# A change to a kernel

A Trainium2 kernel in raw Bass for eight cores. Each change is traced through the code before it is run; then its result is given, and at the end why.

## The reference

~~~python
import math
import jax, jax.numpy as jnp
from jax import lax
import numpy as np
D_MODEL = 2048
BATCH = 8
SEQ = 2048
DEPTH = 1
GRID_W = 64
CTX_LEN = 256
HEAD_DIM = 128
N_HEADS = 8
N_KV_HEADS = 2
Q_PER_KV = N_HEADS // N_KV_HEADS
ATTN_W = N_HEADS * HEAD_DIM
KV_W = N_KV_HEADS * HEAD_DIM
POOL_WINDOWS = (2, 4, 8, 16)
N_POOL_GROUPS = len(POOL_WINDOWS)
POOL_W = D_MODEL // 2
POOL_GROUP_W = POOL_W // N_POOL_GROUPS
MIX_W = POOL_W + ATTN_W
PROJ_W = POOL_W + ATTN_W + 2 * KV_W
D_FF = ((8 * D_MODEL // 3 + 255) // 256) * 256
ROPE_THETA = 10000.0
AXIS_ROT = HEAD_DIM // 2
Q_BLOCK = 128
EPS = 1e-6
N_MOD = 6
kernel_name = "hybrid_pool_gqa_dit_block"
def _rmsnorm(x, g):
    xf = x.astype(jnp.float32)
    y = xf * lax.rsqrt(jnp.mean(xf * xf, axis=-1, keepdims=True) + EPS)
    return (y * g.astype(jnp.float32)).astype(x.dtype)
def _split_proj(p):
    pool = p[..., :POOL_W]
    q = p[..., POOL_W:POOL_W + ATTN_W]
    k = p[..., POOL_W + ATTN_W:POOL_W + ATTN_W + KV_W]
    v = p[..., POOL_W + ATTN_W + KV_W:]
    return pool, q, k, v
def _heads_q(q):
    B, T, _ = q.shape
    return q.reshape(B, T, N_KV_HEADS, Q_PER_KV, HEAD_DIM)
def _heads_kv(k):
    B, T, _ = k.shape
    return k.reshape(B, T, N_KV_HEADS, HEAD_DIM)
def _axial_angles(T):
    n_rows = T // GRID_W
    rows = jnp.repeat(jnp.arange(n_rows, dtype=jnp.float32), GRID_W)
    cols = jnp.tile(jnp.arange(GRID_W, dtype=jnp.float32), n_rows)
    freqs = ROPE_THETA ** (-jnp.arange(0, AXIS_ROT, 2, dtype=jnp.float32) / AXIS_ROT)
    ang = jnp.concatenate([rows[:, None] * freqs, cols[:, None] * freqs], axis=-1)
    return jnp.cos(ang), jnp.sin(ang)
def _rope_2d(x, cos, sin):
    extra = x.ndim - 3
    cos = cos.reshape(cos.shape[0], *([1] * extra), cos.shape[-1])
    sin = sin.reshape(sin.shape[0], *([1] * extra), sin.shape[-1])
    xf = x.astype(jnp.float32).reshape(*x.shape[:-1], HEAD_DIM // 2, 2)
    x1, x2 = xf[..., 0], xf[..., 1]
    out = jnp.stack([x1 * cos - x2 * sin, x1 * sin + x2 * cos], axis=-1)
    return out.reshape(x.shape).astype(x.dtype)
def _attend(q, k, v):
    B, T = q.shape[0], q.shape[1]
    nb = T // Q_BLOCK
    scale = 1.0 / math.sqrt(HEAD_DIM)
    qb = q.reshape(B, nb, Q_BLOCK, N_KV_HEADS, Q_PER_KV, HEAD_DIM).transpose(1, 0, 2, 3, 4, 5)
    def one_block(q_blk):
        s = jnp.einsum('bqkgd,bskd->bkgqs', q_blk, k,
                       preferred_element_type=jnp.float32) * scale
        p = jax.nn.softmax(s, axis=-1).astype(v.dtype)
        return jnp.einsum('bkgqs,bskd->bqkgd', p, v)
    o = lax.map(one_block, qb)
    return o.transpose(1, 0, 2, 3, 4, 5).reshape(B, T, ATTN_W)
def _pool_mixer(u, w_grp, scale):
    B, T, _ = u.shape
    uf = u.astype(jnp.float32).reshape(B, T, N_POOL_GROUPS, POOL_GROUP_W)
    cs = jnp.concatenate([jnp.zeros_like(uf[:, :1]), jnp.cumsum(uf, axis=1)], axis=1)
    t = jnp.arange(T)[:, None]
    half = jnp.array(POOL_WINDOWS, dtype=jnp.int32)[None, :] // 2
    lo = jnp.clip(t - half, 0, T)
    hi = jnp.clip(t + half, 0, T)
    gi = jnp.arange(N_POOL_GROUPS)[None, :]
    win_mean = (cs[:, hi, gi] - cs[:, lo, gi]) / (hi - lo).astype(jnp.float32)[None, :, :, None]
    pooled = (win_mean - uf).astype(u.dtype)
    mixed = jnp.einsum('btgc,gcd->btgd', pooled, w_grp).reshape(B, T, POOL_W)
    return mixed * scale
def _swiglu(h, w_gate, w_up, w_down):
    return (jax.nn.silu(h @ w_gate) * (h @ w_up)) @ w_down
def setup_inputs(seed: int = 0) -> dict:
    key = jax.random.key(seed)
    ks = jax.random.split(key, 18)
    f32 = jnp.float32
    def nrm(k, shape, fan_in, mult=1.0):
        return jax.random.normal(k, shape, f32) * (mult * fan_in ** -0.5)
    return {
        "x": jax.random.normal(ks[0], (BATCH, SEQ, D_MODEL), f32),
        "c": jax.random.normal(ks[1], (BATCH, D_MODEL), f32),
        "ctx": jax.random.normal(ks[2], (BATCH, CTX_LEN, D_MODEL), f32),
        "c_ctx": jax.random.normal(ks[3], (D_MODEL,), f32),
        "w_ada": nrm(ks[4], (DEPTH, D_MODEL, N_MOD * D_MODEL), D_MODEL, 0.5),
        "b_ada": 0.02 * jax.random.normal(ks[5], (DEPTH, N_MOD * D_MODEL), f32),
        "norm_mix": 1.0 + 0.05 * jax.random.normal(ks[6], (DEPTH, D_MODEL), f32),
        "norm_ffn": 1.0 + 0.05 * jax.random.normal(ks[7], (DEPTH, D_MODEL), f32),
        "w_in": nrm(ks[8], (DEPTH, D_MODEL, PROJ_W), D_MODEL),
        "pool_w": nrm(ks[9], (DEPTH, N_POOL_GROUPS, POOL_GROUP_W, POOL_GROUP_W), POOL_GROUP_W),
        "pool_scale": 1.0 + 0.1 * jax.random.normal(ks[10], (DEPTH, POOL_W), f32),
        "q_norm": 1.0 + 0.05 * jax.random.normal(ks[11], (DEPTH, HEAD_DIM), f32),
        "k_norm": 1.0 + 0.05 * jax.random.normal(ks[12], (DEPTH, HEAD_DIM), f32),
        "w_out": nrm(ks[13], (DEPTH, MIX_W, D_MODEL), MIX_W),
        "w_gate": nrm(ks[14], (DEPTH, D_MODEL, D_FF), D_MODEL),
        "w_up": nrm(ks[15], (DEPTH, D_MODEL, D_FF), D_MODEL),
        "w_down": nrm(ks[16], (DEPTH, D_FF, D_MODEL), D_FF),
        "final_norm": 1.0 + 0.05 * jax.random.normal(ks[17], (D_MODEL,), f32),
    }
def reference(x, c, ctx, c_ctx, w_ada, b_ada, norm_mix, norm_ffn, w_in, pool_w,
              pool_scale, q_norm, k_norm, w_out, w_gate, w_up, w_down, final_norm):
    T = x.shape[1]
    cos, sin = _axial_angles(T)
    for layer in range(DEPTH):
        mod_lat = jax.nn.silu(c) @ w_ada[layer] + b_ada[layer]
        mod_ctx = jax.nn.silu(c_ctx) @ w_ada[layer] + b_ada[layer]
        sh_m, sc_m, g_m, sh_f, sc_f, g_f = jnp.split(mod_lat, N_MOD, axis=-1)
        csh_m, csc_m, cg_m, csh_f, csc_f, cg_f = jnp.split(mod_ctx, N_MOD, axis=-1)
        last = layer == DEPTH - 1
        hc = _rmsnorm(ctx, norm_mix[layer]) * (1.0 + csc_m) + csh_m
        if last:
            kv_c = hc @ w_in[layer][:, POOL_W + ATTN_W:]
            k_c, v_c = kv_c[..., :KV_W], kv_c[..., KV_W:]
        else:
            p_c, q_c, k_c, v_c = _split_proj(hc @ w_in[layer])
        k_c = _rmsnorm(_heads_kv(k_c), k_norm[layer])
        v_c = _heads_kv(v_c)
        hx = _rmsnorm(x, norm_mix[layer]) * (1.0 + sc_m[:, None]) + sh_m[:, None]
        p_x, q_x, k_x, v_x = _split_proj(hx @ w_in[layer])
        q_x = _rope_2d(_rmsnorm(_heads_q(q_x), q_norm[layer]), cos, sin)
        k_x = _rope_2d(_rmsnorm(_heads_kv(k_x), k_norm[layer]), cos, sin)
        k_all = jnp.concatenate([k_c, k_x], axis=1)
        v_all = jnp.concatenate([v_c, _heads_kv(v_x)], axis=1)
        attn_x = _attend(q_x, k_all, v_all)
        pool_x = _pool_mixer(p_x, pool_w[layer], pool_scale[layer])
        mix_x = jnp.concatenate([pool_x, attn_x], axis=-1) @ w_out[layer]
        if not last:
            q_c = _rmsnorm(_heads_q(q_c), q_norm[layer])
            attn_c = _attend(q_c, k_c, v_c)
            pool_c = _pool_mixer(p_c, pool_w[layer], pool_scale[layer])
            ctx = ctx + cg_m * (jnp.concatenate([pool_c, attn_c], axis=-1) @ w_out[layer])
            hfc = _rmsnorm(ctx, norm_ffn[layer]) * (1.0 + csc_f) + csh_f
            ctx = ctx + cg_f * _swiglu(hfc, w_gate[layer], w_up[layer], w_down[layer])
        x = x + g_m[:, None] * mix_x
        hf = _rmsnorm(x, norm_ffn[layer]) * (1.0 + sc_f[:, None]) + sh_f[:, None]
        x = x + g_f[:, None] * _swiglu(hf, w_gate[layer], w_up[layer], w_down[layer])
    return _rmsnorm(x, final_norm)
~~~

## The kernel

This version passes the check below. Parts that the changes do not touch are left out, as marked.

~~~python
import contextlib
import math
import numpy as np
import concourse.bass as bass
import concourse.mybir as mybir
from concourse.bass_utils import run_bass_kernel_spmd
F32 = mybir.dt.float32
BF16 = mybir.dt.bfloat16
AF = mybir.ActivationFunctionType
ALU = mybir.AluOpType
AX = mybir.AxisListType
T = 2048
D = 2048
CTX = 256
DFF = 5632
NF = 44
EPS = 1e-6
POOL_WINDOWS = (2, 4, 8, 16)
ENGS = ("pe", "act", "dve", "pool", "sp")
GRAIN = 256
class Sched:
    def __init__(self):
        self.prog = {e: [] for e in ENGS}
        self.cnt = {}
        self.lastw = {}
        self.readers = {}
        self.seen = {e: {} for e in ENGS}
    @staticmethod
    def _flat(keys):
        out = []
        for k in keys:
            if isinstance(k, list):
                out.extend(k)
            else:
                out.append(k)
        return out
    def _collect(self, eng, reads, writes):
        toks = {}
        def add(k, v):
            if toks.get(k, 0) < v:
                toks[k] = v
        for r in reads:
            t = self.lastw.get(r)
            if t is not None:
                add(*t)
            if isinstance(r, tuple) and r[0] == "ps":
                for k, v in self.readers.get(r, {}).items():
                    if k != eng:
# ... lines 49 to 56 left out
    def _emit_waits(self, eng, toks, skip_self):
        for k in sorted(toks):
            v = toks[k]
            if k == eng and skip_self:
                continue
            if self.seen[eng].get(k, 0) >= v:
                continue
            self.seen[eng][k] = v
            self.prog[eng].append(("wait", k, v))
    def _record(self, tok, reads, writes):
        k, v = tok
        for r in reads:
            d = self.readers.setdefault(r, {})
            if d.get(k, 0) < v:
                d[k] = v
        for w in writes:
            self.lastw[w] = tok
            self.readers[w] = {}
    def op(self, eng, fns, reads=(), writes=()):
        if callable(fns):
            fns = [fns]
        reads, writes = self._flat(reads), self._flat(writes)
        toks = self._collect(eng, reads, writes)
        self._emit_waits(eng, toks, skip_self=(eng == "pe"))
        self.cnt[eng] = self.cnt.get(eng, 0) + 1
        tok = (eng, self.cnt[eng])
        self.prog[eng].append(("op", fns, eng, 1))
        self._record(tok, reads, writes)
        return tok
    def dma(self, queue, out, in_, group, reads=(), writes=(), slow=False):
        reads, writes = self._flat(reads), self._flat(writes)
        toks = self._collect(queue, reads, writes)
        if self.cnt.get(group, 0) > 0:
            toks[group] = self.cnt[group]
        self._emit_waits(queue, toks, skip_self=False)
        self.cnt[group] = self.cnt.get(group, 0) + 16
        tok = (group, self.cnt[group])
        self.prog[queue].append(("op", [lambda e, o=out, i=in_: e.dma_start(out=o, in_=i, allow_slow_non_contiguous=True) if slow else e.dma_start(out=o, in_=i)], group, 16))
        self._record(tok, reads, writes)
        return tok
    def final_wait(self, eng, groups):
        toks = {g: self.cnt[g] for g in groups if self.cnt.get(g, 0) > 0}
        self._emit_waits(eng, toks, skip_self=False)
    def generate(self, nc):
        keys = [k for k, v in self.cnt.items() if v > 0]
        with contextlib.ExitStack() as st:
            sems = {k: st.enter_context(nc.semaphore("s_" + str(k))) for k in keys}
            block = st.enter_context(nc.Block())
            def run(engname):
                def body(e):
                    for item in self.prog[engname]:
                        if item[0] == "wait":
                            e.wait_ge(sems[item[1]], item[2])
                        else:
                            _, fns, semk, inc = item
                            ins = None
                            for f in fns:
                                ins = f(e)
                            ins.then_inc(sems[semk], inc)
                return body
            block.tensor(run("pe"))
            block.scalar(run("act"))
            block.vector(run("dve"))
            block.gpsimd(run("pool"))
            block.sync(run("sp"))
class Buf:
    def __init__(self, arena, width, off, shape, dt):
# ... lines 124 to 126 left out
        for d in shape[1:]:
            nb *= d
        assert off % 4 == 0 and nb % 4 == 0 and off + nb <= width * 4, (off, shape)
        self.nb = nb
        self.end = off + nb
        a = arena[:, off // 4:(off + nb) // 4]
        if dt != F32:
            a = a.bitcast(dt)
        if len(shape) == 3:
            a = a.rearrange("p (a b) -> p a b", a=shape[1])
        elif len(shape) == 4:
            a = a.rearrange("p (a b c) -> p a b c", a=shape[1], b=shape[2])
        self.ap = a
    def k(self, *sel):
        dims = self.shape[1:]
        sel = list(sel) + [None] * (len(dims) - len(sel))
        runs = [(0, 1)]
        for d, s in zip(dims, sel):
            lo, hi = (0, d) if s is None else ((s, s + 1) if isinstance(s, int) else s)
            if (lo, hi) == (0, d):
                runs = [(b * d, n * d) for b, n in runs]
            else:
                runs = [((b + i) * d + lo, hi - lo) for b, n in runs for i in range(n)]
        out = set()
        for b, n in runs:
            a0 = self.off + b * self.esz
            a1 = a0 + n * self.esz
            out.update(range(a0 // GRAIN, (a1 - 1) // GRAIN + 1))
        return sorted(out)
def build_program():
    nc = bass.Bass("TRN2", target_bir_lowering=False)
    def din(name, shape):
        return nc.dram_tensor(name, list(shape), F32, kind="ExternalInput").ap()
    x_d = din("x", [T, D])
    ctx_d = din("ctx", [CTX, D])
    cc_d = din("cc", [128, 2, 16])
    wada_d = din("wada", [8, 128, 16, 512])
    wadat_d = din("wadat", [64, 128, D])
    bcol_d = din("bcol", [128, 96])
    vecs_d = din("vecs", [128, 40])
    gqk_d = din("gqk", [2, 128])
    fn_d = din("fn", [D])
    win_d = din("win", [5, 128, 16, 512])
    pw_d = din("pw", [128, 4, 2, 256])
    wo_d = din("wo", [8, 128, 4096])
    wgu_d = din("wgu", [NF, 128, 4096])
    wd_d = din("wd", [16, 128, 11 * 512])
    cmat_d = din("cmat", [128, 21, 128])
    rope_d = din("rope", [128, 2, 16, 64])
    pfix_d = din("pfix", [128, 4, 2, 8])
    crow_d = din("crow", [D])
    grow_d = nc.dram_tensor("grow", [2, 128, 16], F32, kind="Internal").ap()
    out_d = nc.dram_tensor("out", [T, D], F32, kind="ExternalOutput").ap()
    s = Sched()
    with contextlib.ExitStack() as st:
        ARENA_W = 53200
        arena = st.enter_context(nc.sbuf_tensor("arena", [128, ARENA_W], F32))
        P = [st.enter_context(nc.psum_tensor("ps%d" % i, [128, 1024], F32)) for i in range(4)]
        def buf(off, shape, dt):
            return Buf(arena, ARENA_W, off, shape, dt)
        def bank(b):
            return P[b // 2][:, (b % 2) * 512:(b % 2) * 512 + 512]
        def bank_bf(b, n):
            return bank(b).bitcast(BF16)[:, 0:n * 128].rearrange("p (a b) -> p a b", a=n)
        def ps(b):
            return ("ps", b)
        O_QT, O_CP, O_GB, O_SM, O_OV = 0, 32768, 65536, 90112, 93696
        QT = buf(O_QT, [128, 8, T], BF16)
        CP = buf(O_CP, [128, 8, T], BF16)
        GB = buf(O_GB, [128, 3, D], F32)
        small = {"o": O_SM}
        def sm(shape, dt):
            b = buf(small["o"], shape, dt)
            small["o"] += b.nb
            assert small["o"] <= O_OV
            return b.ap
# ... lines 203 to 208 left out
        sc2 = sm([128, 16, 2], BF16)
        cc = sm([128, 2, 16], F32)
        stat = sm([128, 64], F32)
        pfix = sm([128, 4, 2, 8], F32)
# ... lines 213 to 217 left out
        def cat(j):
            return (CP, j) if j < 8 else (QT, j - 8)
        def cat_ap(j, c0, c1):
            b_, jj = cat(j)
            return b_.ap[:, jj, c0:c1]
        def cat_k(j, c0, c1):
            b_, jj = cat(j)
            return b_.k(jj, (c0, c1))
        HX = [buf(O_OV + g * 16384, [128, 16, 512], BF16) for g in range(4)]
        U = [buf(O_OV + 65536 + i * 16384, [128, 16, 512], BF16) for i in range(2)]
        kT = buf(O_OV + 98304, [128, 2, T + CTX], BF16)
        V = buf(O_OV + 107520, [128, 18, 2, 130], BF16)
        gS = buf(O_OV + 116992, [128, 2, 128], F32)
        assert V.end <= gS.off and gS.end <= ARENA_W * 4
        wring = [buf(O_CP + i * 16384, [128, 16, 512], BF16) for i in range(2)]
        xt = [buf(O_QT + i * 8192, [128, D], F32) for i in range(2)] + [buf(O_GB + 8192 + i * 8192, [128, D], F32) for i in range(2)]
# ... lines 234 to 245 left out
        wt = [buf(HX[0].off + i * 8192, [128, D], F32) for i in range(3)]
        crow = buf(HX[0].off + 24576, [128, D], F32)
        o = HX[2].off
        bands = buf(o, [128, 20, 128], BF16); o += 5120
# ... lines 250 to 252 left out
        pooled = [buf(o + i * 2048, [128, 2, 512], BF16) for i in range(2)]; o += 4096
        E = [buf(o + i * 2048, [128, 1024], BF16) for i in range(4)]; o += 8192
        osb = [buf(o + i * 1024, [128, 512], BF16) for i in range(2)]; o += 2048
        assert o <= HX[3].end
        x1 = buf(O_OV, [128, 8, D], F32)
        o = x1.end
        ring = [buf(o + i * 11264, [128, 5632], BF16) for i in range(2)]; o += 22528
        sg = [buf(o + i * 2048, [128, 512], F32) for i in range(2)]; o += 4096
        tmp3 = [buf(o + i * 2048, [128, 512], F32) for i in range(2)]; o += 4096
        actT = buf(o, [128, 11, 1024], BF16)
        xn3 = [buf(o + 4096 + i * 4096, [128, D], BF16) for i in range(4)]; o += 22528
        assert o <= ARENA_W * 4, o
        s.dma("sp", cc, cc_d, "g_cc", writes=["cc"])
        s.dma("sp", bcol, bcol_d, "g_sm0", writes=["bcol"])
        s.dma("sp", vecs, vecs_d, "g_sm1", writes=["vecs"])
        s.dma("pool", ident, cmat_d[:, 0, :], "g_id", writes=["ident"])
        s.op("act", lambda e: e.activation(out=sc2[:, :, 0], in_=cc[:, 0, :], func=AF.Silu), reads=["cc"], writes=["sc2a"])
        s.op("act", lambda e: e.activation(out=sc2[:, :, 1], in_=cc[:, 1, :], func=AF.Silu), reads=["cc"], writes=["sc2b"])
        def wada_mods(ch, slot, b):
            part = ch // 4
            base = part * 16 + (ch % 4) * 4
            modps = bank(b)[:, 0:128].rearrange("p (a b) -> p a b", b=2)
            def piece(blk):
                s.op("pe", [lambda e, kc=kc: e.matmul(modps[:, base + blk, :], lhsT=slot.ap[:, kc, blk * 128:(blk + 1) * 128], rhs=sc2[:, kc, :],
                                                      start=(kc == 0), stop=(kc == 15)) for kc in range(16)],
                     reads=[slot.k(), "sc2a", "sc2b"], writes=[ps(b)])
                if blk == 3:
                    s.op("dve", lambda e: e.tensor_tensor(out=modsb[:, base:base + 4, :], in0=modps[:, base:base + 4, :],
                                                          in1=bcol[:, base:base + 4].unsqueeze(2).to_broadcast([128, 4, 2]), op=ALU.add),
                         reads=[ps(b), "bcol"], writes=["mod%d" % part, ("mod", ch)])
            return [lambda blk=blk: piece(blk) for blk in range(4)]
        def win_load(n, sl, after=()):
            s.dma("pool", wring[sl].ap, win_d[n], "g_w%d" % sl, reads=after, writes=[wring[sl].k()])
        def wada_load(ch, dst, group, after=()):
            s.dma("pool", dst.ap, wada_d[ch], group, reads=after, writes=[dst.k()])
        def row_src(k):
            return x_d[k * 128:(k + 1) * 128, :] if k < 16 else ctx_d[(k - 16) * 128:(k - 15) * 128, :]
        def xt_of(k):
            return xt[k % 4] if k < 16 else xt[k - 14]
        def xn_of(k):
            return xn[k % 8] if k < 16 else xn[k - 10]
        def x_load(k, after=()):
            t_ = xt_of(k)
            s.dma("pool", t_.ap, row_src(k), "g_x%d" % xt.index(t_), reads=after, writes=[t_.k()])
        def x_rows(k):
            t_, n_ = xt_of(k), xn_of(k)
            sl = k % 4
            ss, rs = xst[:, sl:sl + 1], xst[:, 4 + sl:5 + sl]
            s.op("act", lambda e: e.activation(out=n_.ap, in_=t_.ap, func=AF.Square, accum_out=ss), reads=[t_.k()], writes=[n_.k(), ("ss", sl)])
            s.op("act", lambda e: e.activation(out=ss, in_=ss, func=AF.Sqrt, scale=1.0 / D, bias=EPS), reads=[("ss", sl)], writes=[("ss", sl)])
            s.op("dve", lambda e: e.reciprocal(out=rs, in_=ss), reads=[("ss", sl)], writes=[("rs", sl)])
            s.op("dve", lambda e: e.tensor_scalar(out=n_.ap, in0=t_.ap, scalar1=rs, scalar2=None, op0=ALU.mult), reads=[t_.k(), ("rs", sl)], writes=[n_.k(), ("row", k)])
        tcnt = {"i": 0}
        def x_turn(g, jp):
            nt = 4 if g < 4 else 2
            b = 4 + tcnt["i"] % 3
            W = nt * 128
# ... lines 310 to 323 left out
            else:
                s.op("act", lambda e: e.activation(out=dst, in_=src, func=AF.Copy), reads=[ps(b)], writes=[dk])
            tcnt["i"] += 1
        def scale_win(slot, kcs):
            for kc in kcs:
                s.op("dve", lambda e, kc=kc: e.tensor_scalar(out=slot.ap[:, kc, :], in0=slot.ap[:, kc, :], scalar1=ABv[:, 0, kc:kc + 1], scalar2=None, op0=ALU.mult),
                     reads=[slot.k(kc), ("AB0", kc // 4)], writes=[slot.k(kc)])
        def modulate(g):
            a = 0 if g < 4 else 1
            for j in range(16):
                h_ = HX[g] if g < 4 else hxc
                v, vk = h_.ap[:, j, :], h_.k(j)
                s.op("dve", lambda e, j=j, v=v: e.tensor_scalar(out=v, in0=v, scalar1=ABv[:, a, j:j + 1], scalar2=modsb[:, j, a:a + 1], op0=ALU.mult, op1=ALU.add),
                     reads=[vk, ("AB%d" % a, j // 4), ("mod", j // 4)], writes=[vk])
        def inproj(slot, t, b, kcs=range(16), ctx=False):
            src, t = (hxc, t) if ctx else (HX[t // 4], t % 4)
            s.op("pe", [lambda e, kc=kc: e.matmul(bank(b), lhsT=src.ap[:, kc, t * 128:(t + 1) * 128], rhs=slot.ap[:, kc, :], start=(kc == 0), stop=(kc == 15)) for kc in kcs],
                 reads=[slot.k((kcs[0], kcs[-1] + 1)), src.k((kcs[0], kcs[-1] + 1), (t * 128, (t + 1) * 128))], writes=[ps(b)])
        def u_out(n, t, b):
            u_ = U[n]
            if t % 2:
                s.op("dve", lambda e: e.tensor_copy(out=u_.ap[:, t, :], in_=bank(b)), reads=[ps(b)], writes=[u_.k(t)])
            else:
                s.op("act", lambda e: e.activation(out=u_.ap[:, t, :], in_=bank(b), func=AF.Copy), reads=[ps(b)], writes=[u_.k(t)])
        ascale = [wring[1], HX[2], HX[3], ashift[0]]
        for k in range(4):
            x_load(k)
        wada_load(4, ascale[0], "g_a0")
        s.dma("sp", gqk[:, 0, :], gqk_d[0].partition_broadcast(128), "g_sm0", writes=["gq"])
        s.dma("sp", gqk[:, 1, :], gqk_d[1].partition_broadcast(128), "g_sm1", writes=["gk"])
        s.dma("sp", pfix, pfix_d, "g_pfix", writes=["pfix"])
        for k in range(4):
            x_rows(k)
            x_load(k + 4)
        win_load(0, 0)
        for c in range(1, 4):
            wada_load(4 + c, ascale[c], "g_a%d" % c)
        for jp in range(8):
            x_turn(0, jp)
        for k in range(4, 8):
            x_rows(k)
            x_load(k + 4)
        KT = 7
        for c in range(4):
            for piece in wada_mods(4 + c, ascale[c], 7):
                piece()
            for a in range(2):
                s.op("dve", lambda e, a=a, c=c: e.scalar_tensor_tensor(out=ABv[:, a, 4 * c:4 * c + 4], in0=modsb[:, 16 + 4 * c:20 + 4 * c, a], scalar=1.0, in1=vecs[:, 4 * c:4 * c + 4],
                                                                       op0=ALU.add, op1=ALU.mult),
                     reads=[("mod", 4 + c), "vecs"], writes=[("AB%d" % a, c)])
# ... lines 374 to 387 left out
        def shift_chunk(c):
            for piece in wada_mods(c, ashift[c % 2], 7):
                piece()
# ... lines 391 to 395 left out
        for t in range(KT, 16):
# ... lines 397 to 412 left out
            if t == 9:
                for k in (16, 17):
                    x_load(k)
                s.dma("pool", rope.ap, rope_d, "g_rope", writes=[rope.k()])
                wada_load(0, ashift[0], "g_a3")
            if t == 12:
# ... lines 419 to 455 left out
        def g_tables(n):
            kind, t, _ = items[n]
            a = 0 if kind == "q" else 1
            tb = tabs[n % 4]
            cv = rope.ap[:, 0, t, :].unsqueeze(2).to_broadcast([128, 64, 2])
            sv = rope.ap[:, 1, t, :].unsqueeze(2).to_broadcast([128, 64, 2])
            gv = gqk[:, a, :].rearrange("p (i t) -> p i t", t=2)
            gs = gS.ap[:, a, :].rearrange("p (i t) -> p i t", t=2)
            s.op("pool", lambda e: e.tensor_tensor(out=tb.ap[:, 0, :].rearrange("p (i t) -> p i t", t=2), in0=gv, in1=cv, op=ALU.mult),
                 reads=["gq" if a == 0 else "gk", rope.k()], writes=[tb.k(0)])
            s.op("pool", lambda e: e.tensor_tensor(out=tb.ap[:, 1, :].rearrange("p (i t) -> p i t", t=2), in0=gs, in1=sv, op=ALU.mult),
                 reads=[("gS", a, 0), ("gS", a, 1), rope.k()], writes=[tb.k(1)])
        def nh_of(n):
            return 4 if items[n][0] == "q" else 2
        def st_mm(n):
            kind, t, wn = items[n]
            inproj(wring[slots[wn]], t, (n + 4) % 6, ctx=(kind == "c"))
            if kind in "qk":
                g_tables(n)
        def st_square(n):
            kind, t, wn = items[n]
            b = (n + 4) % 6
            W = nh_of(n) * 128
            s.op("act", lambda e: e.activation(out=junk.ap[:, 0:W], in_=bank(b)[:, 0:W], func=AF.Square), reads=[ps(b)], writes=[junk.k((0, W))])
        def st_reduce(n):
            nh = nh_of(n)
            ss = sqs[n % 3][:, 0:nh]
            s.op("dve", lambda e: e.tensor_reduce(out=ss, in_=junk.ap[:, 0:nh * 128].rearrange("p (h d) -> p h d", h=nh), axis=AX.X, op=ALU.add),
                 reads=[junk.k((0, nh * 128))], writes=[("sqs", n % 3)])
            s.op("act", lambda e: e.activation(out=ss, in_=ss, func=AF.Sqrt, scale=1.0 / 128, bias=EPS), reads=[("sqs", n % 3)], writes=[("sqs", n % 3)])
        def st_scale(n):
            kind, t, wn = items[n]
            nh, b = nh_of(n), (n + 4) % 6
            ss, rq = sqs[n % 3][:, 0:nh], rqs[n % 3][:, 0:nh]
            if kind in "kc":
                kt = t if kind == "c" else 2 + t
                s.op("act", lambda e: e.activation(out=V.ap[:, kt, :, 0:128], in_=bank(b)[:, 256:512].rearrange("p (g d) -> p g d", g=2), func=AF.Copy),
                     reads=[ps(b)], writes=[V.k(kt)])
            s.op("dve", lambda e: e.reciprocal(out=rq, in_=ss), reads=[("sqs", n % 3)], writes=[("rqs", n % 3)])
            s.op("act", [lambda e, h=h: e.activation(out=qn[n % 2].ap[:, h * 128:(h + 1) * 128], in_=bank(b)[:, h * 128:(h + 1) * 128], func=AF.Copy, scale=rq[:, h:h + 1])
                         for h in range(nh)],
                 reads=[ps(b), ("rqs", n % 3)], writes=[qn[n % 2].k()])
        def st_rope(n, part):
            kind, t, wn = items[n]
            nh = nh_of(n)
            W = nh * 128
            q_, tb = qn[n % 2], tabs[n % 4]
            q3 = q_.ap[:, 0:W].rearrange("p (h d) -> p h d", h=nh)
            q4 = q_.ap[:, 0:W].rearrange("p (h i t) -> p h i t", h=nh, t=2)
            r_ = qr[n % 2]
            if kind == "c":
                if part == 0:
                    s.op("dve", lambda e: e.tensor_tensor(out=r_.ap[:, 0:W].rearrange("p (h d) -> p h d", h=nh), in0=q3, in1=gqk[:, 1, :].unsqueeze(1).to_broadcast([128, nh, 128]), op=ALU.mult),
                         reads=[q_.k(), "gk"], writes=[r_.k()])
                return
            if part == 0:
                s.op("dve", lambda e: e.tensor_tensor(out=t1.ap[:, 0:W].rearrange("p (h d) -> p h d", h=nh), in0=q3, in1=tb.ap[:, 0, :].unsqueeze(1).to_broadcast([128, nh, 128]), op=ALU.mult),
                     reads=[q_.k(), tb.k(0)], writes=[t1.k()])
            elif part == 1:
                s.op("dve", lambda e: e.tensor_tensor(out=t2.ap[:, 0:W].rearrange("p (h i t) -> p h i t", h=nh, t=2), in0=q4[:, :, :, ::-1],
                                                      in1=tb.ap[:, 1, :].rearrange("p (i t) -> p i t", t=2).unsqueeze(1).to_broadcast([128, nh, 64, 2]), op=ALU.mult),
                     reads=[q_.k(), tb.k(1)], writes=[t2.k()])
            else:
                s.op("dve", lambda e: e.tensor_tensor(out=r_.ap[:, 0:W], in0=t1.ap[:, 0:W], in1=t2.ap[:, 0:W], op=ALU.add),
                     reads=[t1.k(), t2.k()], writes=[r_.k()])
        def st_turn(n):
            b = 6 + n % 2
            pT = bank_bf(b, nh_of(n))
            s.op("pe", [lambda e, h=h: e.transpose(out=pT[:, h, :], in_=qr[n % 2].ap[:, h * 128:(h + 1) * 128], identity=ident) for h in range(nh_of(n))],
                 reads=[qr[n % 2].k(), "ident"], writes=[ps(b)])
        def st_out(n):
            kind, t, wn = items[n]
            b = 6 + n % 2
            if kind == "q":
                h0 = (wn - 2) * 4
                dst, dk = QT.ap[:, h0:h0 + 4, t * 128:(t + 1) * 128], QT.k((h0, h0 + 4), (t * 128, (t + 1) * 128))
            else:
                c = t * 128 if kind == "c" else CTX + t * 128
                dst, dk = kT.ap[:, :, c:c + 128], kT.k(None, (c, c + 128))
            pT = bank_bf(b, nh_of(n))
            s.op("act", lambda e: e.activation(out=dst, in_=pT, func=AF.Copy), reads=[ps(b)], writes=[dk])
        def wt_load(blk):
            if blk < 64:
                s.dma("sp", wt[blk % 3].ap, wadat_d[blk], "g_wt%d" % (blk % 3), writes=[wt[blk % 3].k()])
        def wt_sum(blk):
            w_ = wt[blk % 3]
            s.op("dve", lambda e: e.scalar_tensor_tensor(out=w_.ap, in0=w_.ap, scalar=1.0, in1=crow.ap, op0=ALU.mult, op1=ALU.mult, accum_out=modf[:, blk:blk + 1]),
                 reads=[w_.k(), crow.k()], writes=[w_.k(), ("mf", blk)])
            wt_load(blk + 3)
            if blk % 16 == 15:
                q = blk // 16
                mv = modf[:, 16 * q:16 * q + 16]
                s.op("dve", lambda e: e.tensor_tensor(out=mv, in0=mv, in1=bcol[:, 32 + 16 * q:48 + 16 * q], op=ALU.add),
                     reads=[("mf", i) for i in range(16 * q, 16 * q + 16)] + ["bcol"], writes=[("mfp", q)])
                if q in (0, 3):
                    gi = q // 3
                    s.dma("pool", grow_d[gi], mv, "g_gr", reads=[("mfp", q)], writes=[("grow", gi)])
                    s.dma("pool", GB.ap[:, 2, :], grow_d[gi].rearrange("p b -> (p b)").partition_broadcast(128), "g_gb", reads=[("grow", gi)], writes=[GB.k(2)])
                    s.op("pool", lambda e: e.tensor_copy(out=GB.ap[:, gi, :].rearrange("q (b p) -> q b p", b=16), in_=GB.ap[:, 2, :].rearrange("q (p b) -> q b p", b=16)),
                         reads=[GB.k(2)], writes=[GB.k(gi)])
        def pool_pieces(idx):
            g, i = idx // 4, idx % 4
            w = POOL_WINDOWS[g]
            pl = pooled[idx % 2]
            Ug = U[g // 2]
            def window(kc, b):
                c0 = (g % 2) * 256 + kc * 128
                fns, rk = [], []
                for tb in range(4):
                    tblk = 4 * i + tb
                    lst = [(tblk, 3 if tblk == 0 else (4 if tblk == 15 else 0))]
                    if tblk > 0:
                        lst.append((tblk - 1, 1))
                    if tblk < 15:
                        lst.append((tblk + 1, 2))
                    for li, (sb_, bt) in enumerate(lst):
                        rk += Ug.k(sb_, (c0, c0 + 128))
                        fns.append(lambda e, tb=tb, sb_=sb_, bt=bt, li=li, nl=len(lst):
                                   e.matmul(bank(b)[:, tb * 128:(tb + 1) * 128], lhsT=Ug.ap[:, sb_, c0:c0 + 128], rhs=bands.ap[:, g * 5 + bt, :], start=(li == 0), stop=(li == nl - 1)))
                s.op("pe", fns, reads=[rk, bands.k()], writes=[ps(b)])
                s.op("dve", lambda e: e.tensor_scalar(out=pl.ap[:, kc, :], in0=bank(b), scalar1=1.0 / w, scalar2=None, op0=ALU.mult), reads=[ps(b)], writes=[pl.k(kc)])
                if i in (0, 3):
                    lo, e_ = (0, 0) if i == 0 else (504, 1)
                    s.op("dve", lambda e: e.tensor_tensor(out=pl.ap[:, kc, lo:lo + 8], in0=bank(b)[:, lo:lo + 8], in1=pfix[:, g, e_, :], op=ALU.mult),
                         reads=[ps(b), "pfix"], writes=[pl.k(kc)])
            def mix(dc, b):
                c = g * 2 + dc
                s.op("pe", [lambda e, kc=kc: e.matmul(bank(b), lhsT=poolw.ap[:, g, kc, dc * 128:(dc + 1) * 128], rhs=pl.ap[:, kc, :], start=(kc == 0), stop=(kc == 1)) for kc in range(2)],
                     reads=[poolw.k(g), pl.k()], writes=[ps(b)])
                s.op("dve", lambda e: e.tensor_scalar(out=CP.ap[:, c, i * 512:(i + 1) * 512], in0=bank(b), scalar1=vecs[:, 32 + c:33 + c], scalar2=None, op0=ALU.mult),
                     reads=[ps(b), "vecs"], writes=[CP.k(c, (i * 512, (i + 1) * 512))])
            return [lambda: window(0, 6), lambda: window(1, 6), lambda: mix(0, 6), lambda: mix(1, 6)]
        units = [(i, h) for i in range(4) for h in range(8)]
        steps = [(u, pr) for u in range(32) for pr in range(9)]
        ot = P[2][:].rearrange("p (a c) -> p a c", a=2)
        def emit_qk(si):
            u, pr = steps[si]
            i, h = units[u]
            pp = si % 2
            s.op("pe", [lambda e, c=c: e.matmul(P[pp][:, c * 512:(c + 1) * 512], lhsT=kT.ap[:, h // 4, (2 * pr + c) * 128:(2 * pr + c + 1) * 128],
                                                rhs=QT.ap[:, h, i * 512:(i + 1) * 512], start=True, stop=True) for c in range(2)],
                 reads=[kT.k(h // 4, (2 * pr * 128, (2 * pr + 2) * 128)), QT.k(h, (i * 512, (i + 1) * 512))], writes=[ps(2 * pp), ps(2 * pp + 1)])
            s.op("act", lambda e: e.activation(out=E[si % 4].ap, in_=P[pp][:], func=AF.Exp), reads=[ps(2 * pp), ps(2 * pp + 1)], writes=[E[si % 4].k()])
        def emit_pv(si):
            u, pr = steps[si]
            i, h = units[u]
            g = h // 4
            Eb = E[si % 4]
            fns = []
            for c in range(2):
                ch = 2 * pr + c
                for qb in range(4):
                    fns.append(lambda e, c=c, ch=ch, qb=qb: e.matmul(bank(4 + qb // 2)[:, (qb % 2) * 129:(qb % 2) * 129 + 129],
                                                                     lhsT=Eb.ap[:, c * 512 + qb * 128:c * 512 + (qb + 1) * 128], rhs=V.ap[:, ch, g, 0:129],
                                                                     start=(ch == 0 and qb % 2 == 0), stop=(ch == 17), skip_group_check=True))
            s.op("pe", fns, reads=[Eb.k(), V.k((2 * pr, 2 * pr + 2))], writes=[ps(4), ps(5)])
            if pr == 8:
                r_, ob = rD[u % 2], osb[u % 2]
                s.op("dve", lambda e: e.reciprocal(out=r_.rearrange("p (a b) -> p a b", a=2), in_=ot[:, :, 128:258:129]), reads=[ps(4), ps(5)], writes=[("rD", u % 2)])
                s.op("dve", lambda e: e.tensor_tensor(out=ob.ap.rearrange("p (a b c) -> p a b c", a=2, b=2), in0=ot[:, :, 0:258].rearrange("p a (b c) -> p a b c", b=2)[:, :, :, 0:128],
                                                      in1=r_.rearrange("p (a b) -> p a b", a=2).unsqueeze(3).to_broadcast([128, 2, 2, 128]), op=ALU.mult),
                     reads=[ps(4), ps(5), ("rD", u % 2)], writes=[ob.k()])
        def emit_ot(u):
            i, h = units[u]
            ob = osb[u % 2]
            pT = bank_bf(7, 4)
            s.op("pe", [lambda e, qb=qb: e.transpose(out=pT[:, qb, :], in_=ob.ap[:, qb * 128:(qb + 1) * 128], identity=ident) for qb in range(4)],
                 reads=[ob.k(), "ident"], writes=[ps(7)])
            s.op("dve", lambda e: e.tensor_copy(out=QT.ap[:, h, i * 512:(i + 1) * 512], in_=bank(7).bitcast(BF16)[:, 0:512]), reads=[ps(7)], writes=[QT.k(h, (i * 512, (i + 1) * 512))])
        fill = {}
        for u in range(0, 32, 2):
            for at, f in zip((1, 6, 10, 15), pool_pieces(u // 2)):
                fill[u * 9 + at] = f
        at_si = {"i": -1}
        wn = {"i": 0}
        def attention_step():
            si = at_si["i"]
            at_si["i"] += 1
            if si + 1 < len(steps):
                emit_qk(si + 1)
            if si in fill:
                fill[si]()
            if si >= 1:
                emit_pv(si - 1)
            if si >= 9 and si < len(steps) and steps[si][1] == 4:
                emit_ot(steps[si][0] - 1)
            if 0 <= si < len(steps) and steps[si][1] in ((2, 4, 7) if steps[si][0] % 2 else (2, 4)) and wn["i"] < 64:
                wt_sum(wn["i"])
                wn["i"] += 1
        NI = len(items)
        for n in range(NI + 4):
            def has(m):
                return 0 <= m < NI
            if has(n):
                st_mm(n)
                if n == 17:
                    win_load(3, 0)
                if n == NI - 7:
                    s.dma("sp", crow.ap, crow_d.partition_broadcast(128), "g_sm0", writes=[crow.k()])
                    for blk in range(3):
                        wt_load(blk)
                if n == NI - 1:
                    s.op("act", lambda e: e.activation(out=crow.ap, in_=crow.ap, func=AF.Silu), reads=[crow.k()], writes=[crow.k()])
                if n == NI - 3:
                    s.dma("pool", poolw.ap, pw_d, "g_pw", writes=[poolw.k()])
                    s.dma("pool", bands.ap, cmat_d[:, 1:21, :], "g_bands", writes=[bands.k()])
            if has(n - 1):
                st_square(n - 1)
            if has(n - 4):
                st_out(n - 4)
            if has(n - 2):
                st_rope(n - 2, 0)
            if has(n - 1):
                st_reduce(n - 1)
            if has(n - 2):
                st_rope(n - 2, 1)
            if has(n - 1):
                st_scale(n - 1)
            if has(n - 2):
                st_rope(n - 2, 2)
            if has(n - 3):
                st_turn(n - 3)
            if n >= NI:
                attention_step()
        while at_si["i"] <= len(steps):
            attention_step()
        emit_ot(31)
        s.dma("sp", GB.ap[:, 2, :], fn_d.partition_broadcast(128), "g_sm0", writes=[GB.k(2)])
        s.op("dve", lambda e: e.scalar_tensor_tensor(out=ABv[:, 2, :], in0=modf[:, 32:48], scalar=1.0, in1=vecs[:, 16:32], op0=ALU.add, op1=ALU.mult),
             reads=[("mfp", 2), "vecs"], writes=["AB2"])
        items3 = []
        for p in range(2):
            items3 += [("wo", k) for k in range(8)]
            for q in range(4):
                items3 += [("wgu", 11 * q + f) for f in range(11)] + [("wd", 4 * q + n) for n in range(4)]
        r3 = {"next": 0, "cons": 0}
        def ring3_load():
            i = r3["next"]
            if i >= len(items3):
                return
            kind, k = items3[i]
            src = {"wo": wo_d, "wgu": wgu_d, "wd": wd_d}[kind][k]
            W = 5632 if kind == "wd" else 4096
            s.dma("pool", ring[i % 2].ap[:, 0:W], src, "g_r3_%d" % (i % 2), writes=[ring[i % 2].k((0, W))])
            r3["next"] += 1
        def ring3_take():
            i = r3["cons"]
            r3["cons"] += 1
            return ring[i % 2]
        ssp = stat[:, 16:48].rearrange("p (a b) -> p a b", a=8)
        tcount = {"i": 0}
        def evac_residual(b, t, n, gidx, squares):
            tb, jb = tmp3[tcount["i"] % 2], sg[tcount["i"] % 2]
            tcount["i"] += 1
            cr = (n * 512, (n + 1) * 512)
            xs = x1.ap[:, t, cr[0]:cr[1]]
            s.op("dve", lambda e: e.tensor_tensor(out=tb.ap, in0=bank(b), in1=GB.ap[:, gidx, cr[0]:cr[1]], op=ALU.mult), reads=[ps(b), GB.k(gidx, cr)], writes=[tb.k()])
            s.op("dve", lambda e: e.tensor_tensor(out=xs, in0=tb.ap, in1=xs, op=ALU.add), reads=[tb.k(), x1.k(t, cr)], writes=[x1.k(t, cr)])
            if squares:
                s.op("act", lambda e: e.activation(out=jb.ap, in_=xs, func=AF.Square, accum_out=ssp[:, t, n:n + 1]), reads=[x1.k(t, cr)], writes=[jb.k(), ("ssp", t, n)])
        def rstd_of(t):
            ss, rs = stat[:, 48 + t:49 + t], stat[:, 56 + t:57 + t]
            s.op("dve", lambda e: e.tensor_reduce(out=ss, in_=ssp[:, t, :], axis=AX.X, op=ALU.add), reads=[("ssp", t, n_) for n_ in range(4)], writes=[("ss3", t)])
            s.op("act", lambda e: e.activation(out=ss, in_=ss, func=AF.Sqrt, scale=1.0 / D, bias=EPS), reads=[("ss3", t)], writes=[("ss3", t)])
            s.op("dve", lambda e: e.reciprocal(out=rs, in_=ss), reads=[("ss3", t)], writes=[("rs3", t)])
            return rs
        def x1_load(p, t):
            r0 = p * 1024 + t * 128
            s.dma("sp", x1.ap[:, t, :], x_d[r0:r0 + 128, :], "g_x3%d" % (t % 2), writes=[x1.k(t)])
        def outproj_part(c0, n, kh, slot, tiles):
            w3 = slot.ap[:, 0:4096].rearrange("p (k c) -> p k c", k=8)
            for t in tiles:
                tr = (c0 + t * 128, c0 + (t + 1) * 128)
                s.op("pe", [lambda e, kc=kc, t=t, tr=tr: e.matmul(bank(t), lhsT=cat_ap(kh * 8 + kc, *tr), rhs=w3[:, kc, :],
                                                                  start=(kh == 0 and kc == 0), stop=(kh == 1 and kc == 7)) for kc in range(8)],
                     reads=[slot.k((0, 4096))] + [cat_k(kh * 8 + kc, *tr) for kc in range(8)], writes=[ps(t)])
                if kh == 1:
                    evac_residual(t, t, n, 0, True)
        def normalize(st_):
            for q_ in range(4):
                t = st_ * 4 + q_
                rs = rstd_of(t)
                s.op("act", lambda e, t=t, q_=q_, rs=rs: e.activation(out=xn3[q_].ap, in_=x1.ap[:, t, :], func=AF.Copy, scale=rs),
                     reads=[("rs3", t), x1.k(t)], writes=[xn3[q_].k()])
        def transposed(c0, st_, jh, b0):
            cr = (c0 + st_ * 512, c0 + (st_ + 1) * 512)
            for jp in range(4):
# ... lines 743 to 749 left out
                for half in range(2):
# ... lines 751 to 757 left out
                    else:
                        s.op("act", lambda e, j=j, src=src, hf=hf: e.activation(out=hf, in_=src, func=AF.Identity, scale=ABv[:, 2, j:j + 1], bias=modf[:, 16 + j:17 + j]),
                             reads=[ps(b), "AB2", ("mfp", 1)], writes=[cat_k(j, *cr)])
        unit = {"i": 0}
        def gate_up(c0, fl, st_, slot):
# ... lines 763 to 771 left out
            ar = (st_ * 512, (st_ + 1) * 512)
            s.op("act", lambda e: e.activation(out=sgb.ap, in_=bank(gb_), func=AF.Silu), reads=[ps(gb_)], writes=[sgb.k()])
            s.op("dve", lambda e: e.tensor_tensor(out=actT.ap[:, fl, ar[0]:ar[1]], in0=bank(ub_), in1=sgb.ap, op=ALU.mult),
                 reads=[ps(ub_), sgb.k()], writes=[actT.k(fl, ar)])
        for _ in range(2):
# ... lines 777 to 779 left out
        for p in range(2):
# ... lines 781 to 825 left out
            for t in range(8):
                rs = rstd_of(t)
                s.op("dve", lambda e, t=t, rs=rs: e.scalar_tensor_tensor(out=x1.ap[:, t, :], in0=x1.ap[:, t, :], scalar=rs, in1=GB.ap[:, 2, :], op0=ALU.mult, op1=ALU.mult),
                     reads=[x1.k(t), ("rs3", t), GB.k(2)], writes=[x1.k(t)])
                s.dma("sp", out_d[c0 + t * 128:c0 + (t + 1) * 128, :], x1.ap[:, t, :], "g_st%d" % (t % 2), reads=[x1.k(t)])
                if p == 0 and t >= 1:
                    x1_load(1, t - 1)
            if p == 0:
                x1_load(1, 7)
        s.final_wait("sp", ["g_st0", "g_st1"])
        s.generate(nc)
    return nc
# ... lines 838 to 854 left out
        last = inwin - np.diag(cnt_last.astype(np.float32))
        for k, mtx in enumerate((self_, prev, nxt, first, last)):
            cm[:, 1 + g * 5 + k, :] = mtx
        pfix[:, g, 0, :] = 1.0 / cnt_first[0:8]
        pfix[:, g, 1, :] = 1.0 / cnt_last[120:128]
    return cm, pfix
def _rope_tables():
    n_rows = T // 64
    rows = np.repeat(np.arange(n_rows, dtype=np.float32), 64)
    cols = np.tile(np.arange(64, dtype=np.float32), n_rows)
    freqs = (np.float32(10000.0) ** (-np.arange(0, 64, 2, dtype=np.float32) / np.float32(64))).astype(np.float32)
    ang = np.concatenate([rows[:, None] * freqs, cols[:, None] * freqs], axis=-1).astype(np.float32)
    cos = np.cos(ang).astype(np.float32).reshape(16, 128, 64).transpose(1, 0, 2)
    sin = np.sin(ang).astype(np.float32).reshape(16, 128, 64).transpose(1, 0, 2)
    return np.ascontiguousarray(np.stack([cos, sin], axis=1))
def _prep_shared(c_ctx, w_ada, b_ada, norm_mix, norm_ffn, w_in, pool_w, pool_scale, q_norm, k_norm, w_out, w_gate, w_up, w_down, final_norm):
    f = np.float32
    wada = np.ascontiguousarray(np.asarray(w_ada, f)[0][:, 0:2 * D].reshape(16, 128, 8, 512).transpose(2, 1, 0, 3))
    wadat = np.ascontiguousarray(np.asarray(w_ada, f)[0][:, 2 * D:].T).reshape(64, 128, D)
    ba = np.asarray(b_ada, f)[0].reshape(6, 16, 128)
    bcol = np.ascontiguousarray(ba.reshape(96, 128).T)
    vecs = np.zeros((128, 40), f)
    vecs[:, 0:16] = np.asarray(norm_mix, f)[0].reshape(16, 128).T
    vecs[:, 16:32] = np.asarray(norm_ffn, f)[0].reshape(16, 128).T
    vecs[:, 32:40] = np.asarray(pool_scale, f)[0].reshape(8, 128).T
    gqk = np.ascontiguousarray(np.stack([np.asarray(q_norm, f)[0], np.asarray(k_norm, f)[0]]))
    win = np.ascontiguousarray(np.asarray(w_in, f)[0].reshape(16, 128, 5, 512).transpose(2, 1, 0, 3))
    pw = np.ascontiguousarray(np.asarray(pool_w, f)[0].reshape(4, 2, 128, 256).transpose(2, 0, 1, 3))
    wo = np.asarray(w_out, f)[0].reshape(2, 8, 128, 4, 512).transpose(3, 0, 2, 1, 4)
    wo = np.ascontiguousarray(wo).reshape(8, 128, 4096)
    wg = np.asarray(w_gate, f)[0].reshape(16, 128, NF, 128).transpose(2, 1, 0, 3)
    wu = np.asarray(w_up, f)[0].reshape(16, 128, NF, 128).transpose(2, 1, 0, 3)
    wgu = np.ascontiguousarray(np.stack([wg, wu], axis=2)).reshape(NF, 128, 4096)
    wd = np.asarray(w_down, f)[0].reshape(4, 11, 128, 4, 512).transpose(0, 3, 2, 1, 4)
    wd = np.ascontiguousarray(wd).reshape(16, 128, 11 * 512)
    cm, pfix = _pool_consts()
    return dict(wada=wada, wadat=wadat, bcol=bcol, vecs=vecs, gqk=gqk, fn=np.ascontiguousarray(np.asarray(final_norm, f)), win=win, pw=pw,
                wo=wo, wgu=wgu, wd=wd, cmat=cm, rope=_rope_tables(), pfix=pfix)
def make_in_maps(x, c, ctx, c_ctx, **wts):
    shared = _prep_shared(c_ctx, **wts)
    x = np.asarray(x, np.float32)
    c = np.asarray(c, np.float32)
    ctx = np.asarray(ctx, np.float32)
    c_ctx = np.asarray(c_ctx, np.float32)
    maps = []
    for b in range(8):
        cc = np.ascontiguousarray(np.stack([c[b].reshape(16, 128).T, c_ctx.reshape(16, 128).T], axis=1))
        m = dict(shared)
        m["x"] = np.ascontiguousarray(x[b])
        m["ctx"] = np.ascontiguousarray(ctx[b])
        m["cc"] = cc
        m["crow"] = np.ascontiguousarray(c[b])
        maps.append(m)
    return maps
def kernel(x, c, ctx, c_ctx, w_ada, b_ada, norm_mix, norm_ffn, w_in, pool_w, pool_scale, q_norm, k_norm,
           w_out, w_gate, w_up, w_down, final_norm):
    in_maps = make_in_maps(x, c, ctx, c_ctx, w_ada=w_ada, b_ada=b_ada, norm_mix=norm_mix, norm_ffn=norm_ffn, w_in=w_in,
                           pool_w=pool_w, pool_scale=pool_scale, q_norm=q_norm, k_norm=k_norm, w_out=w_out,
                           w_gate=w_gate, w_up=w_up, w_down=w_down, final_norm=final_norm)
    nc = build_program()
    res = run_bass_kernel_spmd(nc, in_maps, core_ids=list(range(8)))
    return np.stack([np.asarray(r["out"], np.float32) for r in res.results], axis=0)
~~~

## The check

Each version is built for the chip and then run in the instruction-level simulator with its race detector on. The run must end, and the outputs must be finite and agree with the reference within bounds. A version can fail by a data race, a semaphore race, a deadlock, NaN or inf, wrong values, a read of memory that it has not written, or a refusal by the build. The simulator fills memory that was never written with NaN and refuses most reads of bytes that still belong to an earlier tile. The race detector takes semaphore waits and drains, with what follows from them, as order. Queue order serves between TensorE's matmuls and transposes, except in the row-tile case below; on another engine it does not order a compute instruction's write after an earlier compute instruction's read, whatever the distance. It also counts as data races, when nothing orders them, two engines on one PSUM bank and 32-partition quadrant, reads included; two matmuls from different row tiles of one tiling mode into one bank and quadrant; and two Pool instructions in which different Q7 cores both read or both write the same 16 partitions, the cores being counted from each operand's start partition. A wait on an engine's compute instruction covers its earlier compute instructions. Most reads of SBUF or PSUM bytes last written under another tensor's name are refused, padding included.

## Change 1, to the kernel above

~~~diff
--- before.py
+++ after.py
@@ -639,7 +639,7 @@
                 emit_pv(si - 1)
             if si >= 9 and si < len(steps) and steps[si][1] == 4:
                 emit_ot(steps[si][0] - 1)
-            if 0 <= si < len(steps) and steps[si][1] in ((2, 4, 7) if steps[si][0] % 2 else (2, 4)) and wn["i"] < 64:
+            if 0 <= si < len(steps) and steps[si][1] in ((2, 4, 7) if steps[si][0] % 2 else (2, 4)) and steps[si][0] > 0 and wn["i"] < 64:
                 wt_sum(wn["i"])
                 wn["i"] += 1
         NI = len(items)
@@ -675,7 +675,7 @@
                 st_rope(n - 2, 2)
             if has(n - 3):
                 st_turn(n - 3)
-            if n >= NI:
+            for _ in range(1 if n == NI else (2 if n > NI else 0)):
                 attention_step()
         while at_si["i"] <= len(steps):
             attention_step()
~~~

### Trace

1. Diff in order.
   - Hunk 1 adds `steps[si][0] > 0` to the `wt_sum` guard. It touches `wt`, `modf`, `GB`, `grow_d` and the `g_wt*` groups in time only.
   - Hunk 2 replaces one `attention_step()` per trip `n >= NI` by one at `n == NI` and two at each later n. It touches PSUM banks 0-6, `E`, `pooled`, `kT`, `QT` and `V` in order only.

2. Hunk 1: are 64 sums still issued? Odd units give 3 and even units 2. Unit 0 gives none, unit 1 gives 3, and each later pair gives 5. After unit 23 the count is 3 + 11*5 = 58; unit 24 makes 60, and unit 25 makes 63. Unit 26 at `pr` 2 issues the 64th. Units run to 31, so `modf` and `GB` are complete before `AB2` and `evac_residual`, and `wt_load(blk + 3)` keeps its pairing. That question closes.

3. Hunk 2: how many items are there? The list is left out, but its only consumer is this loop, and it must fill `kT`/`V` for 16 x tiles and 2 ctx tiles, plus `QT` for 16 tiles with two weights (`h0 = (wn - 2) * 4`). That is 18 + 32 = 50, so NI = 50. `if n == 17: win_load(3, 0)` fits 18 k/c items first.

4. Trips by hand.
   - n=50: si=-1, `emit_qk(0)`.
   - n=51: si=0 gives `emit_qk(1)`; si=1 gives `emit_qk(2)`, `fill[1]` and `emit_pv(0)`.
   - n=52: si=2, 3. n=53: si=4, 5.
   
   Before the change si=1 ran at n=52. `fill[u * 9 + at]` with u=0, at=1 is `window(0, 6)`.

5. Do the earlier QK steps read unfinished `kT` or `QT`? By n=53 the last is `emit_qk(6)`, reading kT columns 1536 to 1792, x tiles 10 and 11. Items 47 to 49 are the only ones still to be copied out after n=50. If they are q tiles 13 to 15, they lie outside query columns 0 to 511; if they were k tiles 13 to 15, those columns are not read before their `st_out`. This closes.

6. Banks of the projections: `(n + 4) % 6` for items 47, 48, 49 gives 3, 4, 5. `st_scale(49)`, the last reader, runs at n=50 before any attention step. `emit_qk` on 0-3 and `emit_pv(0)` on 4 and 5 come later, and the `ps` keys make them wait. Closed.

7. Bank 6: is anything pending there when `window(0, 6)` is issued? `b = 6 + n % 2` in `st_turn` and `st_out`. At n=51, `st_turn(n - 3)` is item 48, bank 6. Its copy, `st_out(n - 4)`, comes at n=52. Between them, at n=51 with si=1, `window(0, 6)` runs matmuls with `start=(li == 0)` over all 512 columns of bank 6. The transposed item 48 is overwritten before its reader is issued. In the old order the window came at n=52 after `st_out(48)`.

8. Is that seen as a race? The transposes and window matmuls are both on PE; the Trainium skill's PSUM page says matmul writes land in issue order. `st_out(48)` reads `ps(6)`, whose last writer is now the window, so `lastw` makes ACT wait for it; in `_collect` the reader's loop over `self.readers` for a `ps` key covers the DVE evacuation (its body is partly left out). The accesses are ordered; the content is wrong.

9. What does `st_out(48)` copy? `bank_bf(b, 4)` views the first 256 fp32 words as 512 bf16. The words are window sums for pool group 0 (w=2), differences of bf16 neighbours. Their low halves, read as bf16, hold mantissa bits: two operands three binades apart can leave 0x6000, whose exponent is 192, a value of 2^65. Such patterns are common among 32768 low halves.

10. Item 48 is a q tile, t=14 if the order is as in step 3, so the garbage enters `QT` in columns 1792 to 1919 of four heads. Units with i=3 multiply it with `kT`. `emit_qk` applies `AF.Exp` with no maximum subtracted, so a score of about 1e19 gives inf in `E`. Then numerator and denominator are inf, and `reciprocal` times numerator gives NaN in `osb`. Had item 48 been a k item, `kT` would carry the same values to the same end.

11. Item 49: bank 7, turned at n=52 and copied at n=53; the next use of bank 7 is `emit_ot(0)` at si=13. The second `window`, at si=6, finds bank 6 free. Both close.

12. Weighing: hunk 1 is harmless. Hunk 2 overwrites bank 6 deterministically, with all accesses ordered. Huge queries overflowing the unshifted exponential should be met before any comparison of values, so non-finite values are forecast, with plain wrong values as the alternative.

Verdict before the run: it produces NaN or inf (chance of passing: 3 in 100).

### Result

The version produced NaN or inf.

~~~text
NonfiniteError: ps3 has 1 nonfinite elements, 0.00152587890625%
~~~

## Trying a fix

Step 7 found this fault. `ps3` holds banks 6 and 7; one element at 0.00152587890625% means 65536 read, matching the 128 by 512 bf16 view of `st_out(48)`. One misread half-word is non-finite, as step 9 prepares. The first window must follow that copy, with the doubled steps kept.

~~~diff
--- before.py
+++ after.py
@@ -625,5 +625,5 @@
         fill = {}
         for u in range(0, 32, 2):
-            for at, f in zip((1, 6, 10, 15), pool_pieces(u // 2)):
+            for at, f in zip((2, 6, 10, 15), pool_pieces(u // 2)):
                 fill[u * 9 + at] = f
         at_si = {"i": -1}
~~~

The first window moves to si=2, the first step of trip n=52, behind `st_out(48)`; item 49 uses bank 7, whose next use is si=13. All 64 pool pieces remain, in their old order, and no space is added. In even units the window's scaling now precedes a `wt_sum` in the same step, with keys unchanged. The main remaining risk is a left-out buffer placement overwritten by the earlier `E` writes, though `E` lies over `HX`, which is live until item 49. Chance of passing: 91 in 100.

The patched version passed the check.

The pass confirms that the moved window closes the fault with the doubled steps kept; the patched version was not run on a chip. It is a cure, but it gives up the earlier window slot in every even unit, where unit 0 alone needed it. The 65536 elements do not by themselves single out `st_out(48)`, since the window's own evacuation reads 128 by 512 elements of bank 6 too; but the patched version reads the same sums there and passes, so the non-finite value belongs to the bf16 view. The try's "In even units the window's scaling now precedes a `wt_sum`" does not hold of unit 0, where hunk 1's guard leaves out the sums, nor of units 28 and 30, which come after the 64th sum. "`HX`, which is live until item 49" is false of `HX[2]`: `bands` is loaded over it at `n == NI - 3`. Hunk 1 was not tested alone.

## Why change 1 failed

The deciding rule, program order on a reused bank, comes from the code: `lastw` holds only the latest writer issued, so a copy issued after an overwrite waits for the overwrite. Before the change one step per trip put si=1 at n=52, after `st_out(48)`. A chip would be harmed: the PSUM page says matmul writes land in issue order, so item 48's transposes are lost.

The trace in hindsight. Step 7 decided it. Step 10 is false about where the first non-finite value is met: it places it in `E`, after the exponential. `E` is in SBUF and the scores lie in banks 0 to 3, the tensors `ps0` and `ps1`, while the message names the tensor `ps3`, so the run stopped at the copy out of bank 6. Step 12 repeats this: "Huge queries overflowing the unshifted exponential should be met before any comparison". Step 9's bit pattern 0x6000 is right as 2^65, but that is finite: the message needs a half-word whose eight exponent bits are all ones. "Such patterns are common" was a guess.

Steps 3 to 7, 10 and 11 rested on the left-out item list, which sets the item numbers and so the banks; the result and the pass fit NI=50. Step 9's band contents are partly left out. The patched version keeps hunk 1's guard and passed, which agrees with the count in step 2.

To carry over. When a change moves software-pipelined steps against each other, list for each reused buffer, PSUM bank or SBUF bytes, each write and its later reads in issue order. A scheduler that takes its waits only from accesses already issued will order an overwrite without restoring the lost data.
